# A change to a kernel

A Trainium2 kernel in Tile. Each change is traced through the code before it is run; then its result is given, and at the end why.

## The inputs

From the reference program:

~~~python
D_MODEL = 1024
BATCH = 1
SEQ = 2048
DEPTH = 1
DEC_BATCH = 1
DEC_SEQ = 32
PAST_LEN = 512
CHUNK = 64
D_MIX = D_MODEL
D_POOL = D_MIX // 2
D_HG = D_MIX - D_POOL
POOL_WINDOWS = (2, 4, 8, 16)
N_POOL_GROUPS = len(POOL_WINDOWS)
POOL_GROUP = D_POOL // N_POOL_GROUPS
POOL_HIST = max(POOL_WINDOWS) - 1
HG_HEAD_DIM = 128
HG_HEADS = D_HG // HG_HEAD_DIM
D_IN = D_POOL + 4 * D_HG
D_FF = -(-8 * D_MODEL // (3 * 256)) * 256
EPS = 1e-6
kernel_name = "hymba_pool_hgrn2_stream_step"
_drawn_inputs = setup_inputs
def setup_inputs(seed: int = 0) -> dict:
    key = jax.random.key(seed)
    ks = jax.random.split(key, 20)
    f32 = jnp.float32
    def nrm(k, shape, scale):
        return jax.random.normal(k, shape, f32) * scale
    return {
        "x_prompt": nrm(ks[0], (BATCH, SEQ, D_MODEL), 1.0),
        "x_sample": nrm(ks[1], (DEC_BATCH, DEC_SEQ, D_MODEL), 1.0),
        "cache_pool": nrm(ks[2], (DEPTH, DEC_BATCH, POOL_HIST, D_POOL), 1.0),
        "state_hgrn": nrm(ks[3], (DEPTH, DEC_BATCH, HG_HEADS, HG_HEAD_DIM, HG_HEAD_DIM), 0.5),
        "g_pre_mix": 1.0 + nrm(ks[4], (DEPTH, D_MODEL), 0.05),
        "w_in": nrm(ks[5], (DEPTH, D_MODEL, D_IN), D_MODEL ** -0.5),
        "w_pool": nrm(ks[6], (DEPTH, N_POOL_GROUPS, POOL_GROUP, POOL_GROUP), POOL_GROUP ** -0.5),
        "pool_scale": 1.0 + nrm(ks[7], (DEPTH, D_POOL), 0.05),
        "lb_logits": nrm(ks[8], (DEPTH + 1, D_HG), 0.5),
        "g_hg_norm": 1.0 + nrm(ks[9], (DEPTH, HG_HEAD_DIM), 0.05),
        "w_out": nrm(ks[10], (DEPTH, D_MIX, D_MODEL), D_MIX ** -0.5),
        "g_post_mix": 1.0 + nrm(ks[11], (DEPTH, D_MODEL), 0.05),
        "g_pre_ffn": 1.0 + nrm(ks[12], (DEPTH, D_MODEL), 0.05),
        "w_gate": nrm(ks[13], (DEPTH, D_MODEL, D_FF), D_MODEL ** -0.5),
        "w_up": nrm(ks[14], (DEPTH, D_MODEL, D_FF), D_MODEL ** -0.5),
        "w_down": nrm(ks[15], (DEPTH, D_FF, D_MODEL), D_FF ** -0.5),
        "g_post_ffn": 1.0 + nrm(ks[16], (DEPTH, D_MODEL), 0.05),
    }
def setup_inputs(seed=0):
    import zlib
    import numpy as np
    out = dict(_drawn_inputs(seed))
    spreads = {}
    factors = {}
    for name, (base, spread) in spreads.items():
        noise = np.random.default_rng([zlib.crc32(name.encode()), seed]).standard_normal(out[name].shape)
        drawn = base * np.exp(spread * noise) if base else spread * noise
        out[name] = __import__('jax').numpy.asarray(drawn.astype(out[name].dtype))
    for name, factor in factors.items():
        out[name] = (out[name] * factor).astype(out[name].dtype)
    return out
~~~

## The kernel

This version passes the check below. Parts that the changes do not touch are left out, as marked.

~~~python
from contextlib import ExitStack
import numpy as np
import concourse.bass as bass
import concourse.tile as tile
from concourse import mybir
F32 = mybir.dt.float32
F32R = mybir.dt.float32r
BF16 = mybir.dt.bfloat16
I32 = mybir.dt.int32
AF = mybir.ActivationFunctionType
ALU = mybir.AluOpType
PSUM = bass.MemoryType.PSUM
P = 128
D = 1024
KD = D // P
# ... lines 16 to 20 left out
NS = 32
# ... lines 22 to 24 left out
NU = 39
NT = 22
NSB = 4
STEP = 1900.0
LOOK = 1
LOOKRAW = 2
TMAX = HALF + NS
CHUNK = 128
NCH = HALF // CHUNK
C_ID = 0
C_MASK = P
NGRP = 6
C_RC = C_MASK + NGRP * 16
C_I4 = C_RC + 4 * 16
C_END = C_I4 + NS
# ... lines 40 to 46 stand in the diff
    s = np.arange(P) % 32
    t = np.arange(32)
    m = []
    ev, od = t[0::2], t[1::2]
    m.append(s[:, None] == ev[None, :])
    m.append((s[:, None] == od[None, :]) | (s[:, None] == od[None, :] - 1))
    for lev in (1, 2, 3, 4):
        h = 1 << lev
        tr = t[(t // h) % 2 == 1]
        m.append((s[:, None] // (2 * h) == tr[None, :] // (2 * h)) & ((s[:, None] // h) % 2 == 0))
    for i, mm in enumerate(m):
        c[:, C_MASK + 16 * i:C_MASK + 16 * (i + 1)] = mm.astype(np.float32)
    for g, w in enumerate(WINDOWS):
        c[:, C_RC + 16 * g:C_RC + 16 * (g + 1)] = 1.0 / np.minimum(np.arange(16) + 1, w).astype(np.float32)[None, :]
    c[:, C_I4:C_I4 + NS] = (s[:, None] == t[None, :]).astype(np.float32)
    return c
def body(tc, ins, outs, cst):
    nc = tc.nc
    ctx = ExitStack()
    with ctx:
# ... lines 67 to 69 left out
        SP = ctx.enter_context(tc.tile_pool(name="sp", bufs=2))
        MM = ctx.enter_context(tc.tile_pool(name="mm", bufs=4, space=PSUM))
# ... lines 72 to 75 left out
        def xtile(name, shape=None):
            return UP.tile(shape or [P, TMAX], F32R, tag="u", name=name)
        def mmbank(name="mmb"):
            return MM.tile([P, 512], F32, tag="mm", name=name)
        def axbank(name="axb"):
            return AX.tile([P, 512], F32, tag="ax", name=name)
        def small(name, shape, bufs=4, dt=F32):
            return SP.tile(shape, dt, tag=name, name=name, bufs=bufs)
        def t2(name, shape=None, dt=F32):
            return TP.tile(shape or [P, 512], dt, tag="t", name=name)
        cons = CP.tile([P, C_END], F32, name="cons")
        x_first = []
        rows = t2("rows", [32, P])
        nc.vector.memset(rows, 0.0)
        for i in range(2):
            xt = ztile("xt", [P, D])
            nc.sync.dma_start(out=xt, in_=ins["x_prompt"][0, i * P:(i + 1) * P, :])
            x_first.append((xt, P))
# ... lines 94 to 104 left out
        w_gate = ins["w_gate"][0]
        w_up = ins["w_up"][0]
        w_down = ins["w_down"][0]
        vec = CP.tile([P, 32], F32, name="vec")
        vps = axbank("vps")
        nc.tensor.transpose(vps[:, 0:32], rows, ident[0:32, 0:32])
        nc.vector.tensor_copy(vec, vps[:, 0:32])
        g_pre, g_ffn, p_scale, g_hg = vec[:, 0:8], vec[:, 8:16], vec[:, 16:20], vec[:, 28:29]
        lbt = CP.tile([P, 5, 4], F32, name="lbt")
        lb, oml = lbt[:, 3], lbt[:, 4]
        def gate_bounds():
            la, lz = vec[:, 20:24], vec[:, 24:28]
            nc.vector.tensor_tensor(lbt[:, 0], la, lz, ALU.max)
            nc.vector.tensor_tensor(lbt[:, 1], la, lbt[:, 0], ALU.subtract)
# ... lines 119 to 151 left out
        def mm(out, l, r, start, stop, ns, more=False):
            nc.tensor.matmul(out, l, r, start=start, stop=stop, skip_group_check=more)
            Pace.t += ns
        def rcost(n):
            return max(107.0, n / 2.4 + 2.5)
        class Task:
            def __init__(self, gen, delay=0.0, after=None):
                self.gen, self.ready, self.after, self.done = gen, Pace.t + delay, after, False
                Pace.tasks.append(self)
            def step(self):
                try:
                    self.ready = Pace.t + next(self.gen)
                except StopIteration:
                    self.done = True
                    Pace.tasks.remove(self)
            def finish(self):
                if self.after is not None and not self.after.done:
                    self.after.finish()
                while not self.done:
                    self.step()
# ... lines 172 to 177 left out
        def split(raw):
            hi, lo = [], []
# ... lines 180 to 187 left out
        def raw_cols(w, c0):
            raw = ztile("wraw", [P, KD * P])
            nc.sync.dma_start(out=raw.rearrange("p (k c) -> p k c", c=P), in_=w[:, c0:c0 + P].rearrange("(k p) c -> p k c", p=P))
            return raw
        def raw_rows2(w, k, c0):
            raw = ztile("wrow", [P, 2 * 512])
            nc.sync.dma_start(out=raw.rearrange("p (k c) -> p k c", c=512),
                              in_=w[k * P:(k + 2) * P, c0:c0 + 512].rearrange("(k p) c -> p k c", p=P))
            return raw
        def raw_down(j):
            raw = ztile("wdr", [P, D])
# ... lines 199 to 205 left out
        def want(fn):
            Stream.items.append(fn)
        def ahead(n):
            its = Stream.items
            while Stream.nraw < min(n + LOOKRAW, len(its)):
                its[Stream.nraw] = its[Stream.nraw]()
                Stream.nraw += 1
            while Stream.nsplit < min(n, len(its)):
# ... lines 214 to 223 left out
        def gemm_cols(w, act, n0, n1, ps):
            _, hi, lo = w
# ... lines 226 to 228 left out
            for k, (ah, al) in enumerate(act):
                wh, wl = (x[k // 4][:, (k % 4) * P:(k % 4 + 1) * P] for x in (hi, lo))
                for a, b in ((wh, ah), (wh, al), (wl, ah)):
                    mm(ps[:, 0:n], a, b[:, n0:n1], i == 0, i == cnt - 1, rcost(n))
                    i += 1
                poll()
        def sumsq(src, r, st):
            junk = SP.tile([P, D], BF16, tag="junk", name="junk", bufs=1)
            nc.scalar.activation(junk[0:r, 0:src.shape[1]], src, AF.Square, accum_out=st)
        def rstd_of(st, r, split2=False):
            if split2:
                nc.gpsimd.tensor_scalar(st[0:r, 2:3], st[0:r, 1:2], 1.0 / D, st[0:r, 2:3], ALU.mult, ALU.add)
            else:
                nc.gpsimd.tensor_scalar(st[0:r, 2:3], st[0:r, 0:1], 1.0 / D, EPS, ALU.mult, ALU.add)
# ... lines 243 to 247 left out
        def to_channels(tiles, dst, gcol, col0, seen=None, which=()):
            n = P * len(tiles)
            per = 512 // n
            for k0 in range(0, KD, per):
                ps = axbank("tps")
                for kk in range(per):
                    for i, xn in enumerate(tiles):
                        c = kk * n + i * P
                        nc.tensor.transpose(ps[:, c:c + P], xn[:, (k0 + kk) * P:(k0 + kk + 1) * P], ident)
                        tick(107)
                for kk in range(per):
                    k = k0 + kk
                    src = ps[:, kk * n:(kk + 1) * n]
                    hi, lo = dst[k]
                    nc.scalar.activation(hi[:, col0:col0 + n], src, AF.Copy, scale=gcol[:, k:k + 1])
                    nc.vector.scalar_tensor_tensor(lo[:, col0:col0 + n], src, gcol[:, k:k + 1],
                                                   hi[:, col0:col0 + n].bitcast(F32), ALU.mult, ALU.subtract)
                if seen is not None:
# ... lines 266 to 273 stand in the diff
                        c = kk * 256 + i * P
                        nc.tensor.transpose(ps[:, c:c + P], xn[:, (2 * kp + kk) * P:(2 * kp + kk + 1) * P], ident)
# ... lines 276 to 313 stand in the diff
            for k in range(KD):
                nc.tensor.transpose(ps[:, k * NS:(k + 1) * NS], xn[0:NS, k * P:(k + 1) * P], ident[0:NS, 0:NS])
                tick(60)
            nc.vector.tensor_tensor(raw, ps[:, 0:KD * NS].rearrange("p (k t) -> p k t", t=NS),
                                    gcol.unsqueeze(2).broadcast_to([P, KD, NS]), ALU.mult)
            for k in range(KD if dst else 0):
                hi, lo = dst[k]
                nc.scalar.copy(hi[:, HALF:TMAX], raw[:, k])
                nc.vector.tensor_tensor(lo[:, HALF:TMAX], raw[:, k], hi[:, HALF:TMAX].bitcast(F32), ALU.subtract)
        def sample_sum(dst, ps, nq):
            nc.scalar.copy(dst, ps[0:32, :])
            for q in range(1, nq):
                nc.vector.tensor_tensor(dst, ps[32 * q:32 * q + 32, :], dst, ALU.add)
        def sample_mm(ps, i, n, l, r):
            q = i % 4
            mm(ps[32 * q:32 * q + 32, :], l, r, i < 4, i >= n - 4, 215.0)
# ... lines 330 to 333 left out
        def make_half(B):
            S = Half()
            S.B = B
            S.T = TMAX if B else HALF
            S.tok0 = HALF if B else 0
            S.blocks = [(0, 352), (352, 704), (704, 1056)] if B else [(0, 512), (512, 1024)]
            return S
        def front_norm(S, tg):
            def channels():
                if S.hT is None:
                    S.hT = [(xtile(f"hThi{k}"), xtile(f"hTlo{k}")) for k in range(KD)]
                    if S.B:
                        S.hsr = SP.tile([P, KD, NS], F32, tag="hs", name="hsr", bufs=1)
                        S.ysr = SP.tile([P, KD, NS], F32, tag="ysr", name="ysr", bufs=1)
            early = not S.B and tg == 0
            xs = list(x_first) if early else []
            if early:
                ahead(0)
            for i in range(len(xs), 4):
                xt = ztile("xt", [P, D])
                r0 = S.tok0 + (tg * 4 + i) * P
                nc.sync.dma_start(out=xt, in_=x_p[r0:r0 + P, :])
                xs.append((xt, P))
            if S.B and tg == 1:
                xq = ztile("xts", [NS, D])
                nc.sync.dma_start(out=xq, in_=x_s)
                xs.append((xq, NS))
            yield 1000.0 if S.B else 0.0
            if early:
                channels()
                for a in (0, 2):
                    for xt, r in xs[a:a + 2]:
                        st = new_stat()
                        sumsq(xt, r, st[0:r, 0:1])
                        nc.vector.tensor_scalar(xt, xt, rstd_of(st, r), None, ALU.mult)
                    yield 2000.0
                    yield from to_channels([x for x, _ in xs[a:a + 2]], S.hT, g_pre, a * P, S.seen[tg], (a // 2,))
                return
            rs = []
            for xt, r in xs:
                st = new_stat()
                sumsq(xt, r, st[0:r, 0:1])
                rs.append(rstd_of(st, r))
            for (xt, r), q in zip(xs, rs):
                nc.vector.tensor_scalar(xt, xt, q, None, ALU.mult)
            xq = xs[4][0] if len(xs) > 4 else None
            xs = [x for x, _ in xs[:4]]
            yield 8000.0 if S.B else 6000.0
            channels()
            yield from to_channels(xs, S.hT, g_pre, tg * 512, S.seen[tg], (0, 1))
            if xq is not None:
# ... lines 385 to 398 left out
        def values(S, tg):
# ... lines 400 to 403 left out
            sps = axbank("vsps") if smp else None
            early = not S.B and tg == 0
# ... lines 406 to 409 left out
            for k, tiles in steps:
                if k not in ws:
                    ws[k] = take(1 if early else 2)
                raw, hi, lo = ws[k]
# ... lines 414 to 417 left out
                for kk in range(2):
                    ah, al = S.hT[k + kk]
                    cs = slice(kk * 512, kk * 512 + 512)
# ... lines 421 to 472 left out
        def put_y(S, k, cols, raw):
            hi, lo = S.y[k]
            nc.scalar.copy(hi[:, cols], raw)
            nc.vector.tensor_tensor(lo[:, cols], raw, hi[:, cols].bitcast(F32), ALU.subtract)
        def hgrn(S, H, h):
            B, T = S.B, S.T
# ... lines 479 to 487 left out
            def group(goff, src, pick, n=16):
                for c, j, out in blks:
                    c0 = c * P + 32 * j
# ... lines 491 to 494 left out
            def merge(m, tcur):
                nonlocal toff
                L = 1 << m
# ... lines 498 to 508 left out
            def masked(dst, bank, row0, col0, nch, r):
                bv = bank[row0:row0 + r, col0:col0 + 96 * nch].rearrange("p (c x) -> p c x", x=96)
                for i in range(NGRP):
                    mk = cons[row0:row0 + r, C_MASK + 16 * i:C_MASK + 16 * i + 16].bitcast(I32).unsqueeze(1).broadcast_to([r, nch, 16])
                    src = bv[:, :, 16 * i:16 * i + 16]
                    if i == 1 or i == 2:
                        src = bv[:, :, 16:48].rearrange("p c (b y) -> p c b y", y=4)[:, :, :, 2 * i - 2:2 * i]
# ... lines 516 to 522 left out
                    else:
                        L = 1 << (i - 1)
                        o = dst.rearrange("p c (a two l) -> p c a two l", two=2, l=L)[:, :, :, 1, :]
                        mk = mk.rearrange("p c (a l) -> p c a l", l=L)
                        src = src.rearrange("p c (a l) -> p c a l", l=L)
# ... lines 528 to 546 left out
            for c in range(NCH):
                o = 384 + (c % 4) * 32
                for j in (0, 2):
                    c0 = c * P + 32 * j
# ... lines 551 to 591 left out
            for sb in range(2):
                kps = axbank("kps")
                for c in range(4):
                    c0 = (sb * 4 + c) * P
# ... lines 596 to 635 left out
            if B:
# ... lines 637 to 649 left out
                s1 = small("S0", [P, P], bufs=2)
# ... lines 651 to 670 left out
        def pool_window(S, g, e_t, es):
# ... lines 672 to 690 left out
            else:
                nc.vector.tensor_copy(es[:, 0:HIST], shist[:, g, 0:HIST])
                s1, s2 = small("es1", [P, 48], bufs=2), small("es2", [P, 48], bufs=2)
                S.ds[g] = s2 if w in (2, 8) else s1
                window(es, NS, (s1, s2), S.ds[g], False)
        def pool_mix(S, g, e_t, es):
            S.y[g] = (ztile("yhi", dt=F32R), ztile("ylo", dt=F32R))
            d_t = S.d[g]
            for sbk in range(2):
                ps = axbank("pps")
                mm(ps, wpool[:, g, :], d_t[:, sbk * 512:(sbk + 1) * 512], True, True, 858.0)
                hi, lo = S.y[g]
# ... lines 703 to 720 left out
        def project(S, tg):
            tcB[0] = S.B
            smp = S.B and tg == 1
            yms = [ztile("ym", [P, D]) for _ in range(4)]
            yss = ztile("yms", [NS, D]) if smp else None
            sts = [new_stat() for _ in range(5 if smp else 4)]
            for dh in range(2):
                ds = slice(dh * 512, dh * 512 + 512)
                pss = [mmbank("ops") for _ in range(3)] + [axbank("ops")]
                sps = axbank("osps") if smp else None
                for ki in range(0, KD, 2):
                    k = KORDER[ki]
                    raw, hi, lo = take(2)
                    if k == 6:
                        S.hgrn.finish()
                    elif k == 2:
                        S.pools[2].finish()
                    elif k == 0:
                        S.pools[0].finish()
                    for kk in range(2):
                        ah, al = S.y[k + kk]
                        cs = slice(kk * 512, kk * 512 + 512)
                        for i in range(4):
                            ts = slice((tg * 4 + i) * P, (tg * 4 + i + 1) * P)
                            for n, (a, b) in enumerate(((ah, hi[kk]), (ah, lo[kk]), (al, hi[kk]))):
                                mm(pss[i], a[:, ts], b, ki + kk == 0 and n == 0, ki + kk == KD - 1 and n == 2, rcost(512))
                            poll()
                        if smp:
                            sample_mm(sps, ki + kk, KD, S.ysr[:, k + kk, :], raw[:, cs])
                if dh == 0 and tg == 1:
                    S.post[0].finish()
                for i in range(4):
                    nc.vector.tensor_tensor(yms[i][:, ds], pss[i], S.gpm[:, ds], ALU.mult)
                    sumsq(pss[i], P, sts[i][:, dh:dh + 1])
                if smp:
                    sample_sum(yss[:, ds], sps, 4)
                    sumsq(yss[:, ds], NS, sts[4][0:NS, dh:dh + 1])
                    nc.gpsimd.tensor_tensor(yss[:, ds], yss[:, ds], S.gpm[0:NS, ds], ALU.mult)
                if dh == 0:
                    for i in range(5 if smp else 4):
                        r = P if i < 4 else NS
                        nc.gpsimd.tensor_scalar(sts[i][0:r, 2:3], sts[i][0:r, 0:1], 1.0 / D, EPS, ALU.mult, ALU.add)
            S.post.append(Task(post(S, tg, yms, yss, sts), 0.0, after=S.post[-1] if S.post else None))
        def post(S, tg, yms, yss, sts):
            if tg == 0:
                S.F = {}
                if S.B:
                    S.hs2 = SP.tile([P, KD, NS], F32, tag="hs", name="hs2", bufs=1)
            its = []
            for i in range(5 if yss is not None else 4):
                ym, r = (yms[i], P) if i < 4 else (yss, NS)
                r0 = S.tok0 + (tg * 4 + i) * P if i < 4 else SEQ
                xsrc = x_p[r0:r0 + P, :] if i < 4 else x_s
                its.append((ym, r, r0, xsrc, sts[i], rstd_of(sts[i], r, True)))
            yield 600.0
            def stat2(ym, r):
                s2 = new_stat()
                sumsq(ym, r, s2[0:r, 0:1])
                return rstd_of(s2, r)
            def scaled(it, q, act):
# ... lines 781 to 783 left out
                else:
                    nc.vector.tensor_scalar(ym, ym, q, None, ALU.mult)
            def x_halves(r, xsrc):
                xh = [t2("xr") for _ in range(2)]
                for i in range(2):
                    nc.sync.dma_start(out=xh[i][0:r], in_=xsrc[:, i * 512:(i + 1) * 512])
                return xh
            q = [None] * len(its)
            for n, (ym, r, r0, xsrc, st, rs) in enumerate(its):
                xh = x_halves(r, xsrc)
                for i in range(2):
                    ds = slice(i * 512, (i + 1) * 512)
                    nc.vector.scalar_tensor_tensor(ym[:, ds], ym[:, ds], rs, xh[i][0:r], ALU.mult, ALU.add)
                nc.sync.dma_start(out=x1d[r0:r0 + r, :], in_=ym)
                if n >= 1:
                    q[n - 1] = stat2(*its[n - 1][:2])
                if n == 3:
                    scaled(its[0], q[0], False)
                yield 2100.0
            last = len(its) - 1
            q[last] = stat2(*its[last][:2])
# ... lines 805 to 827 stand in the diff
                    out += [(m - 1, 4), (m - 1, 3)]
                out += [(m, 6), (m, 2), (m, 7), (m, 5)]
            return out + [(n - 1, 4), (n - 1, 3)]
        def hidden(S, pair, blk):
# ... lines 832 to 850 stand in the diff
            yield 2500.0
            zps = axbank("zps")
            for c in range(4):
                mm(zps[:, c * NS:(c + 1) * NS], st[:, c * P:(c + 1) * P], cons[:, C_I4:C_I4 + NS], True, True, 215.0)
            sg = small("sgs", [P, 2 * NS], bufs=2)
            nc.scalar.activation(sg, zps[:, 0:2 * NS], AF.Silu)
            nc.vector.tensor_tensor(S.hsm[:, 2 * pair:2 * pair + 2, :].rearrange("p j t -> p (j t)"),
                                    zps[:, 2 * NS:4 * NS], sg, ALU.mult)
# ... lines 859 to 896 stand in the diff
                    wh, wl = wf[:, 0, kk * P:(kk + 1) * P], wf[:, 1, kk * P:(kk + 1) * P]
# ... lines 898 to 909 stand in the diff
                    M.gate = mats[m - 1] if m % 2 else None
                    M.x = mmbank("gx")
# ... lines 912 to 974 stand in the diff
                nc.sync.dma_start(out=xh[i][0:r], in_=x1d[row0:row0 + r, i * 512:(i + 1) * 512])
            return xh
        def finish(fs, r, row0, out, st):
            xh = residual(row0, r)
            rs = rstd_of(st, r, True)
            for i in range(2):
                ds = slice(i * 512, i * 512 + 512)
                nc.vector.scalar_tensor_tensor(fs[i][0:r], fs[i][0:r], rs, xh[i][0:r], ALU.mult, ALU.add)
                nc.sync.dma_start(out=out[:, ds], in_=fs[i][0:r])
        class Down:
            w = [None] * len(GROUPS)
        def down_load(g):
            W = Down.w[g] = Half()
            W.np = len(GROUPS[g])
            W.r = [(raw_down(2 * p), raw_down(2 * p + 1)) for p in GROUPS[g]]
            W.t1, W.t2, W.t3, W.f = [None] * W.np, [None] * W.np, [None] * W.np, {}
        def down_form(g, p):
            W = Down.w[g]
            hi, lo = xtile("dhi", [P, W.np * 512]), xtile("dlo", [P, W.np * 512])
            for i, (r1, r2) in enumerate(W.r):
                b11, b12, b21, b22 = r1[:, 0:512], r1[:, 512:1024], r2[:, 0:512], r2[:, 512:1024]
                if p == 6:
                    W.t1[i], W.t2[i] = t2("t1"), t2("t2")
                    nc.gpsimd.tensor_tensor(W.t1[i], b12, b11, ALU.subtract)
                    nc.gpsimd.tensor_tensor(W.t2[i], b22, W.t1[i], ALU.subtract)
                elif p == 7:
                    W.t3[i] = t2("t3")
                    nc.gpsimd.tensor_tensor(W.t3[i], b22, b12, ALU.subtract)
                elif p == 4:
                    nc.gpsimd.tensor_tensor(W.t2[i], b21, W.t2[i], ALU.subtract)
                src = {1: b11, 2: b21, 3: b22, 4: W.t2[i], 5: W.t1[i], 6: W.t2[i], 7: W.t3[i]}[p]
                cs = slice(i * 512, (i + 1) * 512)
                nc.scalar.copy(hi[:, cs], src)
                nc.vector.tensor_tensor(lo[:, cs], src, hi[:, cs].bitcast(F32), ALU.subtract)
            W.f[p] = (hi, lo)
# ... lines 1010 to 1014 left out
        def down(halves):
            units = [(g, S, tp) for g in range(len(GROUPS)) for S in halves for tp in range(4)]
            U = [Half() for _ in units]
            acc = {}
            sacc = [axbank("sacc") for _ in range(2)]
# ... lines 1020 to 1022 left out
            def fetch(n, p):
                if n < len(units):
                    g, S, tp = units[n]
                    W = Down.w[g]
                    tl = t2("hst", [P, len(GROUPS[g]), 2, P], F32R)
                    nc.sync.dma_start(out=tl.bitcast(F32), in_=S.hd[g][p - 1, tp])
                    U[n].h[p] = tl
            def product(n, p, ps, start):
                g = units[n][0]
                W, h = Down.w[g], U[n].h.pop(p)
                hi, lo = W.f[p]
                for i in range(W.np):
                    cs = slice(i * 512, (i + 1) * 512)
                    ah, al, wh, wl = h[:, i, 0, :], h[:, i, 1, :], hi[:, cs], lo[:, cs]
                    for k, (a, b) in enumerate(((ah, wh), (ah, wl), (al, wh))):
                        mm(ps, a, b, start and i == 0 and k == 0, i == W.np - 1 and k == 2, rcost(512), not start)
                    poll()
            def plus(n, dst, ps):
# ... lines 1041 to 1049 stand in the diff
                f = acc[t][:, dh * 512:dh * 512 + 512]
                if t not in stats:
                    stats[t] = [new_stat(), 0, {}]
                st, _, fs = stats[t]
                sumsq(f, P, st[:, dh:dh + 1])
                if dh == 0:
                    nc.gpsimd.tensor_scalar(st[:, 2:3], st[:, 0:1], 1.0 / D, EPS, ALU.mult, ALU.add)
                fg = fs[dh] = t2("fg")
                (nc.vector if n == len(units) - 1 else nc.gpsimd).tensor_tensor(fg, f, gpf[0][:, dh * 512:dh * 512 + 512], ALU.mult)
                stats[t][1] += 1
                if stats[t][1] == 2:
                    finish(fs, P, t * P, outs[0][0, t * P:(t + 1) * P, :], st)
            def step(n, p):
                g, S, tp = units[n]
                last = g == len(GROUPS) - 1
                u = U[n]
                t = (8 if S.B else 0) + tp
                if p == 1:
                    for q in (t, t + 4):
                        if q not in acc:
                            acc[q] = ztile("acc", [P, D])
                    u.x = mmbank("dx")
                    product(n, 1, u.x, True)
                    plus(n, acc[t][:, 0:512], u.x)
                elif p == 2:
                    z = mmbank("dz")
                    product(n, 2, z, True)
                    add(acc[t][:, 0:512], z)
                    if last:
                        half_done(n, t, 0)
                elif p == 6:
                    product(n, 6, u.x, False)
                    plus(n, acc[t + 4][:, 0:512], u.x)
                elif p == 7:
                    u.y = axbank("dy")
                    product(n, 7, u.y, True)
                elif p == 5:
                    product(n, 5, u.x, False)
                    plus(n, acc[t + 4][:, 512:1024], u.x)
                    add(acc[t + 4][:, 512:1024], u.y)
                    if last:
                        half_done(n, t + 4, 1)
                elif p == 4:
                    product(n, 4, u.y, False)
                    add(acc[t + 4][:, 0:512], u.y)
                    if last:
                        half_done(n, t + 4, 0)
                else:
                    product(n, 3, u.x, False)
                    if g == 0:
                        nc.scalar.copy(acc[t][:, 512:1024], u.x)
                    else:
                        add(acc[t][:, 512:1024], u.x)
                    if last:
                        half_done(n, t, 1)
            def sample(g):
                W = Down.w[g]
# ... lines 1107 to 1111 left out
            def sample_out():
                facc = ztile("facc", [NS, D])
                st = new_stat()
                fs = []
                for dh in range(2):
                    ds = slice(dh * 512, dh * 512 + 512)
                    sample_sum(facc[:, ds], sacc[dh], 4)
                    sumsq(facc[:, ds], NS, st[0:NS, dh:dh + 1])
                    if dh == 0:
                        nc.gpsimd.tensor_scalar(st[0:NS, 2:3], st[0:NS, 0:1], 1.0 / D, EPS, ALU.mult, ALU.add)
# ... lines 1122 to 1149 left out
        for S in halves:
# ... lines 1151 to 1160 left out
        with tc.manual_schedule(engines={mybir.EngineType.PE}):
# ... lines 1162 to 1205 left out
~~~

## The check

Each version is built for the chip and then run in the instruction-level simulator with its race detector on. The run must end, and the outputs must be finite and agree with the reference within bounds. A version can fail by a data race, a semaphore race, a deadlock, NaN or inf, wrong values, a read of memory that it has not written, or a refusal by the build. The simulator fills memory that was never written with NaN and refuses most reads of bytes that still belong to an earlier tile. Tile gives a tile its slot at its first write; tiles of one tag take their slots in the order in which the code first writes them, while other ready work may be reordered; a deadlock over slots is found when the kernel is built.

## Change 1, to the kernel above

~~~diff
--- before.py
+++ after.py
@@ -40,7 +40,8 @@
 NPAIR = NJ // 2
 GROUPS = [[0]] + [[p, p + 1] for p in range(1, NPAIR, 2)]
 PRODUCTS = (1, 2, 3, 4, 5, 6, 7)
-PREP = 6
+PREP = 4
+LEAD = 6
 def shape_constants():
     c = np.zeros((P, C_END), np.float32)
     c[:, C_ID:C_ID + P] = np.eye(P, dtype=np.float32)
@@ -266,8 +267,8 @@
                     for i in which:
                         seen[i] = k0 + per
                 yield (700.0 if seen is None and tcB[0] else 400.0) * per
-        def to_raw(tiles, raws, gcol, c0):
-            for kp in range(4):
+        def to_raw(tiles, raws, gcol, c0, minus=None):
+            for kp in (0, 2, 1, 3):
                 ps = axbank("tps")
                 for kk in range(2):
                     for i, xn in enumerate(tiles):
@@ -276,38 +277,47 @@
                         tick(107)
                 for kk in range(2):
                     k = 2 * kp + kk
-                    src, dst = ps[:, kk * 256:kk * 256 + 256], raws[kp][:, kk * 512 + c0:kk * 512 + c0 + 256]
-                    if kk == 0:
+                    cs = slice(kk * 512 + c0, kk * 512 + c0 + 256)
+                    src, dst = ps[:, kk * 256:kk * 256 + 256], raws[kp][:, cs]
+                    if kp < 2 and minus is not None:
+                        nc.vector.scalar_tensor_tensor(dst, src, gcol[:, k:k + 1], minus[kp][:, cs], ALU.mult, ALU.subtract)
+                    elif kp >= 2 if minus is not None else kk == 0:
                         nc.scalar.activation(dst, src, AF.Copy, scale=gcol[:, k:k + 1])
                     else:
                         nc.vector.tensor_scalar(dst, src, gcol[:, k:k + 1], None, ALU.mult)
                 yield 800.0
         def form(src):
-            hl = []
-            for r in src:
-                hi, lo = xtile("fhi", [P, D]), xtile("flo", [P, D])
+            hl = [(xtile("fhi", [P, D]), xtile("flo", [P, D])) for _ in src]
+            for r, (hi, lo) in zip(src, hl):
                 nc.scalar.copy(hi, r)
+            for r, (hi, lo) in zip(src, hl):
                 nc.vector.tensor_tensor(lo, r, hi.bitcast(F32), ALU.subtract)
-                hl.append((hi, lo))
             return hl
-        def sums(dst, a, b, op, engines):
-            for d, x, y, eng in zip(dst, a, b, engines):
-                eng.tensor_tensor(d, x, y, op)
+        def sums(dst, a, b, op):
+            for d, x, y in zip(dst, a, b):
+                nc.vector.tensor_tensor(d, x, y, op)
         def first_forms(S, raws):
             S.b11, S.b21 = raws[0:2], raws[2:4]
-            S.F[1], S.F[2] = form(S.b11), form(S.b21)
+            S.F[1] = form(S.b11)
+            yield 2000.0
+            S.F[2] = form(S.b21)
         def last_forms(S, raws):
-            b12, b22 = raws[0:2], raws[2:4]
-            v, g = nc.vector, nc.gpsimd
+            t1, b22 = raws[0:2], raws[2:4]
             t2s = [ztile("t2s", [P, D]) for _ in range(2)]
-            sums(S.b11, b12, S.b11, ALU.subtract, (v, g))
-            sums(t2s, b22, S.b11, ALU.subtract, (v, g))
+            sums(t2s, b22, t1, ALU.subtract)
+            yield 1000.0
             S.F[6] = form(t2s)
-            sums(b12, b22, b12, ALU.subtract, (g, g))
-            S.F[7] = form(b12)
-            S.F[5] = form(S.b11)
-            sums(S.b21, S.b21, t2s, ALU.subtract, (g, g))
+            yield 2000.0
+            sums(S.b11, t2s, S.b11, ALU.subtract)
+            yield 2000.0
+            S.F[7] = form(S.b11)
+            yield 2500.0
+            S.F[5] = form(t1)
+            yield 2500.0
+            sums(S.b21, S.b21, t2s, ALU.subtract)
+            yield 2500.0
             S.F[4] = form(S.b21)
+            yield 2500.0
             S.F[3] = form(b22)
         def sample_to_channels(xn, dst, gcol, raw):
             ps = axbank("stps")
@@ -805,23 +815,29 @@
             scaled(its[1], q[1], True)
             yield 500.0 if S.B else 1200.0
             raws = [ztile(f"h2raw{kp}", [P, D]) for kp in range(4)]
-            yield from to_raw(yms[0:2], raws, g_ffn, 0)
+            minus = S.b11 if tg else None
+            yield from to_raw(yms[0:2], raws, g_ffn, 0, minus)
             scaled(its[2], q[2], False)
             scaled(its[3], q[3], True)
             if last == 4:
                 scaled(its[4], q[4], False)
             yield 500.0 if S.B else 1500.0
-            yield from to_raw(yms[2:4], raws, g_ffn, 256)
-            (first_forms if tg == 0 else last_forms)(S, raws)
+            yield from to_raw(yms[2:4], raws, g_ffn, 256, minus)
             if last == 4:
                 sample_to_channels(yss, None, g_ffn, S.hs2)
+            yield 300.0
+            yield from (first_forms if tg == 0 else last_forms)(S, raws)
         def order_of(n, lead):
             out = []
             for a in range(0, lead, 2):
                 out += [(a, 1), (a + 1, 1), (a, 2), (a + 1, 2)]
             if lead:
-                out += [(0, 6), (0, 7), (1, 6), (0, 5), (1, 7), (0, 4), (0, 3), (1, 5), (2, 6), (1, 4), (1, 3), (2, 7),
-                        (3, 6), (2, 5), (3, 7), (2, 4), (2, 3), (3, 5)]
+                out += [(0, 6), (1, 6), (0, 7), (0, 5), (1, 7), (1, 5), (0, 4), (0, 3)]
+                for m in range(2, lead):
+                    if m % 2 == 0:
+                        out += [(m, 6), (m - 1, 4), (m - 1, 3), (m, 7)]
+                    else:
+                        out += [(m, 6), (m - 1, 5), (m, 7), (m - 1, 4), (m - 1, 3), (m, 5)]
             for m in range(lead, n):
                 out.append((m, 1))
                 if m:
@@ -832,19 +848,33 @@
             a11, a21, a12, a22 = blk
             g = next(i for i, grp in enumerate(GROUPS) if pair in grp)
             pi = GROUPS[g].index(pair)
+            blk.clear()
             s1, s2, s3 = (t2("hs") for _ in range(3))
-            nc.gpsimd.tensor_tensor(s1, a21, a22, ALU.add)
-            nc.gpsimd.tensor_tensor(s2, s1, a11, ALU.subtract)
-            nc.gpsimd.tensor_tensor(s3, a11, a21, ALU.subtract)
-            for p, src in ((1, a11), (2, a12), (4, a22), (6, s2), (5, s1), (7, s3), (3, s2)):
-                if p == 3:
-                    nc.gpsimd.tensor_tensor(s2, a12, s2, ALU.subtract)
-                hi, lo = t2("hhi", dt=F32R), t2("hlo", dt=F32R)
-                nc.scalar.copy(hi, src)
-                nc.vector.tensor_tensor(lo, src, hi.bitcast(F32), ALU.subtract)
+            v = nc.vector
+            v.tensor_tensor(s1, a21, a22, ALU.add)
+            v.tensor_tensor(s2, s1, a11, ALU.subtract)
+            src = {1: a11, 2: a12, 4: a22, 5: s1, 6: s2, 7: s3}
+            del blk, a22, s1
+            yield
+            for p in (1, 7, 4, 6, 2, 5, 3):
+                if p == 7:
+                    v.tensor_tensor(s3, a11, a21, ALU.subtract)
+                    del a11, a21, s3
+                if p == 5:
+                    v.tensor_tensor(s2, a12, s2, ALU.subtract)
+                    src[3] = s2
+                    del a12, s2
+                hi = t2("hhi", dt=F32R)
+                nc.scalar.copy(hi, src[p])
+                yield
+                lo = t2("hlo", dt=F32R)
+                v.tensor_tensor(lo, src.pop(p), hi.bitcast(F32), ALU.subtract)
                 for i, tl in enumerate((hi, lo)):
                     nc.sync.dma_start(out=S.hd[g][p - 1, :, :, pi, i, :].rearrange("t p c -> p t c"),
                                       in_=tl.bitcast(F32).rearrange("p (t c) -> p t c", c=P))
+                del hi, lo, tl
+                if p != 3:
+                    yield
         def sample_hidden(S, pair, sps):
             st = t2("sT")
             nc.vector.tensor_copy(st, sps)
@@ -859,38 +889,64 @@
         def gate_up(S, on_last):
             mats = [Half() for _ in range(2 * NPAIR)]
             for m, M in enumerate(mats):
-                M.w, M.r = (w_up if m % 2 else w_gate), [None, None]
-            slots = order_of(len(mats), 4)
+                M.w, M.r, M.f, M.held = (w_up if m % 2 else w_gate), [None, None], {}, m < 4 or m >= LEAD
+                M.early, M.formed, M.sampled = None, set(), not S.B
+            slots = order_of(len(mats), LEAD)
             S.hd = [DP.tile([7, 4, P, len(grp), 2, P], F32, name=f"hd{S.B}{g}") for g, grp in enumerate(GROUPS)]
             if S.B:
                 S.hsm = ztile("hsm", [P, NJ, NS])
-            def load(m, i):
-                if m < len(mats) and mats[m].r[i] is None:
-                    mats[m].r[i] = raw_cols(mats[m].w, (m // 2 * 2 + i) * P)
-            def prep(m, p):
+            jobs, later = [], []
+            def load(m, p):
                 M = mats[m]
-                load(m, 0)
-                if p not in (1, 2):
-                    load(m, 1)
+                if m < LEAD and p == 1:
+                    M.early = raw_cols(M.w, m // 2 * 2 * P)
+                elif p == (6 if m < LEAD else 1):
+                    M.r[0] = raw_cols(M.w, m // 2 * 2 * P)
+                if p == 6:
+                    M.r[1] = raw_cols(M.w, (m // 2 * 2 + 1) * P)
+            def prep_sum(m, p):
+                M = mats[m]
                 r1, r2 = M.r
                 if p == 6:
                     M.s1, M.s2 = t2("s1"), t2("s2")
-                    nc.gpsimd.tensor_tensor(M.s1, r2[:, 0:512], r2[:, 512:1024], ALU.add)
-                    nc.gpsimd.tensor_tensor(M.s2, M.s1, r1[:, 0:512], ALU.subtract)
+                    nc.vector.tensor_tensor(M.s1, r2[:, 0:512], r2[:, 512:1024], ALU.add)
+                    nc.vector.tensor_tensor(M.s2, M.s1, r1[:, 0:512], ALU.subtract)
                 elif p == 7:
                     M.s3 = t2("s3")
-                    nc.gpsimd.tensor_tensor(M.s3, r1[:, 0:512], r2[:, 0:512], ALU.subtract)
+                    nc.vector.tensor_tensor(M.s3, r1[:, 0:512], r2[:, 0:512], ALU.subtract)
                 elif p == 3:
-                    nc.gpsimd.tensor_tensor(M.s2, r1[:, 512:1024], M.s2, ALU.subtract)
-                src = {1: lambda: r1[:, 0:512], 2: lambda: r1[:, 512:1024], 4: lambda: r2[:, 512:1024],
-                       5: lambda: M.s1, 6: lambda: M.s2, 7: lambda: M.s3, 3: lambda: M.s2}[p]()
-                wf = xtile("wf", [P, 2, 512])
-                nc.scalar.copy(wf[:, 0], src)
-                nc.vector.tensor_tensor(wf[:, 1], src, wf[:, 0].bitcast(F32), ALU.subtract)
-                M.f[p] = wf
-                if m >= 3 and p in (6, 7):
-                    load(m + 1, p - 6)
+                    nc.vector.tensor_tensor(M.s2, r1[:, 512:1024], M.s2, ALU.subtract)
+                    M.formed.add(0)
+                    del r1, r2
+                    drop(M)
+            def drop(M):
+                for i in M.formed if M.sampled else ():
+                    M.r[i] = None
+            def source(M, p):
+                if p in (1, 2):
+                    r = M.r[0] if M.early is None else M.early
+                    return r[:, (p - 1) * 512:p * 512]
+                return M.r[1][:, 512:1024] if p == 4 else {5: "s1", 6: "s2", 7: "s3", 3: "s2"}[p]
+            def prep_hi(m, p):
+                M = mats[m]
+                wf = M.f[p] = xtile("wf", [P, 2, 512])
+                src = source(M, p)
+                nc.scalar.copy(wf[:, 0], getattr(M, src) if isinstance(src, str) else src)
+            def prep_lo(m, p):
+                M = mats[m]
+                wf, src = M.f[p], source(M, p)
+                nc.vector.tensor_tensor(wf[:, 1], getattr(M, src) if isinstance(src, str) else src,
+                                        wf[:, 0].bitcast(F32), ALU.subtract)
+                if isinstance(src, str) and p != 6:
+                    delattr(M, src)
+                if p == 2:
+                    M.early = None
+                if p == 4:
+                    M.formed.add(1)
+                    drop(M)
             def product(M, p, ps, start):
+                while p not in S.F:
+                    S.post[1].step()
                 wf, F = M.f.pop(p), S.F[p]
                 for kk in range(4):
                     bh, bl = (x[:, (kk % 2) * 512:(kk % 2) * 512 + 512] for x in F[kk // 2])
@@ -898,12 +954,27 @@
                     for n, (a, b) in enumerate(((wh, bh), (wh, bl), (wl, bh))):
                         mm(ps, a, b, start and kk == 0 and n == 0, kk == 3 and n == 2, rcost(512), not start)
                     poll()
-            def close(M, c):
+            def close(M, name):
+                c = getattr(M, name)
                 if M.gate is None:
-                    nc.scalar.activation(c, c, AF.Silu)
-            def times(M, c, name):
-                if M.gate is not None:
+                    later.append(lambda: nc.scalar.activation(c, c, AF.Silu))
+                else:
                     nc.vector.tensor_tensor(c, c, getattr(M.gate, name), ALU.mult)
+            def sampled(m, M):
+                if not S.B:
+                    return
+                S.post[1].finish()
+                sps = M.sps = axbank("gsps") if m % 2 == 0 else mats[m - 1].sps
+                for i in range(2):
+                    c0 = (m % 2) * 256 + i * P
+                    for k in range(KD):
+                        q = k % 4
+                        mm(sps[32 * q:32 * q + 32, c0:c0 + P], S.hs2[:, k, :], M.r[i][:, k * P:(k + 1) * P],
+                           k < 4, k >= 4, 31.0)
+                M.sampled = True
+                drop(M)
+                if m % 2:
+                    Task(sample_hidden(S, m // 2, sps))
             def step(m, p):
                 M = mats[m]
                 if p == 1:
@@ -912,63 +983,97 @@
                     product(M, 1, M.x, True)
                     M.c11 = t2("c11")
                     nc.scalar.copy(M.c11, M.x)
+                    if not M.held:
+                        M.p1, M.c11 = M.c11, t2("c11")
                 elif p == 2:
-                    z = axbank("gz")
-                    product(M, 2, z, True)
-                    nc.vector.tensor_tensor(M.c11, z, M.c11, ALU.add)
-                    close(M, M.c11)
-                    times(M, M.c11, "c11")
+                    if M.held:
+                        z = axbank("gz")
+                        product(M, 2, z, True)
+                        nc.vector.tensor_tensor(M.c11, z, M.c11, ALU.add)
+                        close(M, "c11")
+                    else:
+                        product(M, 2, M.x, False)
+                        if M.gate is None:
+                            nc.scalar.activation(M.c11, M.x, AF.Silu)
+                        else:
+                            nc.vector.tensor_tensor(M.c11, M.x, M.gate.c11, ALU.mult)
                 elif p == 6:
-                    product(M, 6, M.x, False)
+                    if not M.held:
+                        M.x = mmbank("gx")
+                    product(M, 6, M.x, not M.held)
                     M.c21 = t2("c21")
-                    nc.scalar.copy(M.c21, M.x)
-                    if S.B:
-                        sps = M.sps = axbank("gsps") if m % 2 == 0 else mats[m - 1].sps
-                        load(m, 1)
-                        for i in range(2):
-                            c0 = (m % 2) * 256 + i * P
-                            for k in range(KD):
-                                q = k % 4
-                                mm(sps[32 * q:32 * q + 32, c0:c0 + P], S.hs2[:, k, :], M.r[i][:, k * P:(k + 1) * P],
-                                   k < 4, k >= 4, 56.0)
-                        if m % 2:
-                            Task(sample_hidden(S, m // 2, sps))
+                    if M.held:
+                        nc.scalar.copy(M.c21, M.x)
+                    else:
+                        nc.vector.tensor_tensor(M.c21, M.x, M.p1, ALU.add)
+                    sampled(m, M)
                 elif p == 7:
                     M.y = axbank("gy")
                     product(M, 7, M.y, True)
                 elif p == 5:
                     product(M, 5, M.x, False)
                     M.c22 = t2("c22")
-                    nc.scalar.copy(M.c22, M.x)
-                    nc.vector.tensor_tensor(M.c22, M.y, M.c22, ALU.add)
-                    close(M, M.c22)
-                    times(M, M.c22, "c22")
+                    if M.held:
+                        nc.scalar.copy(M.c22, M.x)
+                    else:
+                        nc.vector.tensor_tensor(M.c22, M.x, M.p1, ALU.add)
+                    def rest():
+                        nc.vector.tensor_tensor(M.c22, M.y, M.c22, ALU.add)
+                        close(M, "c22")
+                    later.append(rest)
                 elif p == 4:
                     product(M, 4, M.y, False)
                     nc.vector.tensor_tensor(M.c21, M.y, M.c21, ALU.add)
-                    close(M, M.c21)
-                    times(M, M.c21, "c21")
+                    close(M, "c21")
                 else:
                     product(M, 3, M.x, False)
                     M.c12 = t2("c12")
+                    src = M.x
+                    if not M.held:
+                        src = M.c12
+                        nc.vector.tensor_tensor(M.c12, M.x, M.p1, ALU.add)
+                        M.p1 = None
                     if M.gate is None:
-                        nc.scalar.activation(M.c12, M.x, AF.Silu)
+                        nc.scalar.activation(M.c12, src, AF.Silu)
                     else:
-                        nc.vector.tensor_tensor(M.c12, M.x, M.gate.c12, ALU.mult)
-                        hidden(S, m // 2, (M.c11, M.c12, M.c21, M.c22))
-            for M in mats:
-                M.f = {}
-            done = 0
+                        nc.vector.tensor_tensor(M.c12, src, M.gate.c12, ALU.mult)
+                        jobs.append(hidden(S, m // 2, [M.c11, M.c12, M.c21, M.c22]))
+                        mats[m - 1] = mats[m] = None
+            def job():
+                if jobs and next(jobs[0], 0) == 0:
+                    jobs.pop(0)
+            nl = ns = nh = nlo = 0
+            def advance(n):
+                nonlocal nl, ns, nh, nlo
+                while nl < min(n + PREP + 6, len(slots)):
+                    load(*slots[nl])
+                    nl += 1
+                while ns < min(n + PREP + 3, len(slots)):
+                    prep_sum(*slots[ns])
+                    ns += 1
+                while nh < min(n + PREP + 2, len(slots)):
+                    prep_hi(*slots[nh])
+                    nh += 1
+                while nlo < min(n + PREP + 1, len(slots)):
+                    prep_lo(*slots[nlo])
+                    nlo += 1
             S.post[0].finish()
             for n, (m, p) in enumerate(slots):
-                if n == 8:
-                    S.post[1].finish()
-                while done < min(n + PREP + 1, len(slots)):
-                    prep(*slots[done])
-                    done += 1
-                    if done == len(slots):
-                        on_last()
+                advance(n)
+                for fn in later[:]:
+                    later.remove(fn)
+                    fn()
+                job()
+                if len(jobs) > 1:
+                    job()
+                if n == len(slots) - 6:
+                    on_last()
                 step(m, p)
+            for fn in later:
+                fn()
+            later.clear()
+            while jobs:
+                job()
         def residual(row0, r):
             xh = [t2("x1r") for _ in range(2)]
             for i in range(2):
@@ -1041,9 +1146,7 @@
                 if units[n][0] == 0:
                     nc.scalar.copy(dst, ps)
                 else:
-                    e = t2("pe")
-                    nc.scalar.copy(e, ps)
-                    nc.gpsimd.tensor_tensor(dst, dst, e, ALU.add)
+                    add(dst, ps)
             def add(dst, ps):
                 nc.vector.tensor_tensor(dst, ps, dst, ALU.add)
             def half_done(n, t, dh):
~~~

### Trace

1. Hunks, in order.
 - Constants: `PREP` 6 to 4, new `LEAD = 6`.
 - `to_raw`: order `(0, 2, 1, 3)`, optional `minus`; touches "tps" banks and the raw tiles.
 - `form`, `sums`, `first_forms`, `last_forms`: the latter two become generators; tag "u", raw tiles, Vector only.
 - `post`: passes `minus`, runs forms after the sample channels.
 - `order_of`: a new interleave for the lead.
 - `hidden`: becomes a generator; tag "t" and `S.hd`.
 - `gate_up`: `held`, `early`, separate load, sum, hi and lo stages, `jobs`, `later`; tags "u", "t", raw tiles, "mm" and "ax" banks.
 - `plus`: drops the "pe" tile for `add`.

2. `to_raw` with `minus`. For tg 1, `minus = S.b11`, the b11 pair of tg 0. Is it written first? `S.b11` is set in `first_forms` on its first step, and the second post task is created with `after=S.post[-1]`; `gate_up` also begins with `S.post[0].finish()`. The destination becomes `src*g - b11`, that is b12 - b11. One PSUM input and one SBUF tensor is legal for Vector: the Trainium skill's PSUM page allows at most one tensor input from PSUM. The columns kk*512 + {0, 256} of width 256 cover all 1024. Closed.

3. `last_forms` algebra. `t2s = b22 - t1`, which is b22 - b12 + b11. Then `S.b11 = t2s - S.b11` gives b22 - b12, the old seventh form. `S.F[5] = form(t1)` is b12 - b11, `S.b21 - t2s` is the old fourth, and `S.F[3] = form(b22)`. Same seven forms as before. `product` has `while p not in S.F: S.post[1].step()`, and every form from 3 to 7 is set there before the generator ends. Closed.

4. The slot list. D_FF = 2816, so there are 22 column blocks, NPAIR = 11 and 22 matrices. With `order_of(22, 6)`:
 - n = 0..3: (0,1) (1,1) (0,2) (1,2)
 - n = 4..7: (2,1) (3,1) (2,2) (3,2)
 - n = 8..11: (4,1) (5,1) (4,2) (5,2)
 - n = 12..19: (0,6) (1,6) (0,7) (0,5) (1,7) (1,5) (0,4) (0,3)
 - n = 20..23: (2,6) (1,4) (1,3) (2,7)
 - n = 24..29: (3,6) (2,5) (3,7) (2,4) (2,3) (3,5)
 - then (4,6) (3,4) (3,3) (4,7), the block for 5, and from m = 6 the old steady pattern, ending (21,4) (21,3).
Each matrix up to 5 gets all seven products; (5,4) and (5,3) follow (6,1). Complete.

5. PSUM banks of tag "mm". The pool is `tc.tile_pool(name="mm", bufs=4, space=PSUM)` and `mmbank` uses `tag="mm"` with no other `bufs`, so four slots. In `step`, p == 1 does `M.x = mmbank("gx")` and then `product(M, 1, M.x, True)`, for every m. How long does each bank live?
 - `M.held` is `m < 4 or m >= LEAD`, so m = 0, 1, 2, 3 are held.
 - A held matrix at p == 2 uses `z = axbank("gz")`, leaving `M.x` alone.
 - At p == 6 it runs `product(M, 6, M.x, not M.held)`, accumulating onto the same bank; p == 5 and p == 3 add again, and the final read is of `M.x` at p == 3.
So banks are taken at n = 0, 1, 4 and 5, and the first freed is that of m = 0 after n = 19.

6. Now n = 8, (4,1). Matrix 4 is not held, but it still calls `mmbank` and needs a slot at its first write, the matmul of product 1. All four slots belong to matrices 0 to 3. Can one of them finish without this matmul? The earliest is m = 0, whose bank is still to be written by (0,6), n = 12, and read after (0,3), n = 19. Those matmuls are issued on TensorE after (4,1) in code order.

7. Does TensorE keep code order? The printed line `with tc.manual_schedule(engines={mybir.EngineType.PE}):` names exactly this engine; its body is left out, so the call to `gate_up` inside it is not seen, though the whole `Pace` accounting of matmul time in code order is written for it. With TensorE in code order, (4,1) waits for the bank of m = 0, which waits for (0,3), which stands behind (4,1). That is a cycle over slots. The previous order needed only four: with lead 4 the old list put (4,1) after (0,3) and beyond, when banks of earlier matrices were back. The non-held path for 4 and 5 frees its bank after p == 2, but that presupposes a fifth bank, and (5,1) at n = 9, before (4,2), would even want a sixth.

8. Could the four slots be more, or reuse a bank by other means? `axbank` is a separate pool, and no line reassigns `M.x` for a held matrix between p == 1 and p == 3. The new `M.x = mmbank("gx")` at p == 6 applies only under `if not M.held`. Nothing gives a bank back early.

9. Remaining places. `hidden`: s1 = a21 + a22, s2 = s1 - a11, s3 = a11 - a21 before a11 and a21 are deleted; s2 is read for p = 6 before p = 5 rewrites it as a12 - s2. `job`: `next(jobs[0], 0) == 0` pops only on exhaustion, since plain `yield` gives None. Sound.

10. `later`: for (0,5) at n = 15 `rest` runs at n = 16 and appends the Silu, run at n = 17; the gate product of (1,5) is in `rest` at n = 18, after it. For (0,2) the Silu runs at n = 3 before the step of (1,2). Order holds.

11. `drop`: `M.formed` gets 0 at p = 3 and 1 at p = 4, and raws go only once `M.sampled`. `sampled` reads `M.r` at p == 6, loaded at p == 6 or 1. With A, `M.sampled` starts True. `prep_lo` deletes s1, s3, s2 after their last use and keeps s2 at p = 6. `plus` becoming `add` is one PSUM and one SBUF input on Vector. These close.

12. Weighing. The algebra and the bookkeeping hold, and every read found has a writer. The bank count does not: four held accumulators fill a four-slot pool and a fifth is first written at slot 8, before any release at slot 19. On an ordered TensorE queue that is met on every schedule, and the slot cycle is expected to be found when the kernel is built. The remaining doubt is the unseen body of the manual schedule. The forecast is a deadlock.

Verdict before the run: it deadlocks (chance of passing: 5 in 100).

### Result

The version deadlocked.

~~~text
DeadlockException: Deadlock detected!
Tile gx_4222 (needed by I-4223, InstMatmult from kernel.py::154) is waiting for a slot of tag 'mm' of pool 'mm' (bufs=4); all of that tag's slots are held by gx_3936, gx_3969, gx_4068, gx_4103.
If the tiles on a line above must be live at the same time, raise bufs= for their tag or give some of them another tag.
  line 1306, in kernel: nc, arrays = build(inputs)
  line 1301, in build: with tile.TileContext(nc) as tc:
~~~

## Trying a fix

Steps 5 to 7 found this fault: gx_4222, first written by I-4223, is matrix 4's bank at n = 8, and gx_3936, gx_3969, gx_4068 and gx_4103 are the accumulators of matrices 0 to 3, which fill bufs=4 until after (0,3).

~~~diff
--- before.py
+++ after.py
@@ -980,5 +980,5 @@
                 if p == 1:
                     M.gate = mats[m - 1] if m % 2 else None
-                    M.x = mmbank("gx")
+                    M.x = mmbank("gx") if M.held else axbank("gx")
                     product(M, 1, M.x, True)
                     M.c11 = t2("c11")
~~~

Matrices 4 and 5 now take their banks for products 1 and 2 from tag "ax" and return them after n = 10 and 11; from product 6 they take "mm" banks, of which several are free by then. At n = 8 to 11 no held product 2 needs a "gz". The risk is the unprinted size of the "ax" pool, shared with the transposes of post, and a hidden shortage of "t" or "u" slots. Chance of passing: 66 in 100.

The patched version passed the check.

The patched version passed, so the slot cycle is gone and no shortage of "ax", "t" or "u" slots showed; it was not run on a chip. The patch cures the fault for the check and keeps `LEAD = 6` and the non-held path. It gives up two "ax" banks to matrices 4 and 5 from their product 1 to product 2, banks that other work of that pool could have used. No printed line needs the same mend.

## Why change 1 failed

The rule comes from the code and the message: a tag with four slots cannot serve a fifth live tile when all four are released only by entries that stand behind the fifth's first write on an engine kept in code order.

Before the change, the list with lead 4 reached (4,1) only after 26 entries, when matrices 0, 1 and 2 were finished and only matrix 3 still held a bank. The longer lead took that protection away.

On a chip. The build stops while the instructions are being ordered, so no program exists and nothing reaches a chip.

The trace in hindsight. Steps 5 to 7 decided it, and their slot numbers recount correctly.

Step 1 is false where it says of the forms "Vector only": `form` still runs `nc.scalar.copy(hi, r)`, and only `sums` is all Vector.

Step 7 rested on the left-out body of the manual schedule for the claim that TensorE keeps code order; the message bears out the cycle that it drew from this. No second fault was named, and the pass of the patched version showed none.

To carry over. When a change lengthens the list of accumulators started before the first is finished, count how many tiles of that PSUM tag are live at each new first write against `bufs`, including tiles whose own path frees them early.
